# A change to a kernel

A Trainium2 kernel in Tile. Each change is traced through the code before it is run; then its result is given, and at the end why.

## The inputs

From the reference program:

~~~python
D_MODEL = 2048
BATCH = 1
SEQ = 512
DEPTH = 1
D_A = D_MODEL // 2
HEAD_SIZE = 64
N_HEADS_A = D_A // HEAD_SIZE
LORA_W = 64
LORA_A = 64
D_B = D_MODEL // 2
CONV_GROUPS = 16
CONV_WIDTH = 3
N_BRANCH = 2
RMS_EPS = 1e-6
GN_EPS = 64e-5
COLS_A = 3 * D_A + LORA_W + LORA_A
OFF_ZA = COLS_A
OFF_B = OFF_ZA + D_A
OFF_GATE = OFF_B + 4 * D_B
N_IN = OFF_GATE + N_BRANCH * D_MODEL
kernel_name = "hybrid_rwkv7_shortconv_gated_merge"
_drawn_inputs = setup_inputs
def setup_inputs(seed: int = 0) -> dict:
    key = jax.random.key(seed)
    ks = jax.random.split(key, 24)
    L, D = DEPTH, D_MODEL
    nrm = lambda k, s, sc: jax.random.normal(k, s, jnp.float32) * sc
    return {
        "x": nrm(ks[0], (BATCH, SEQ, D), 1.0),
        "c": nrm(ks[1], (BATCH, D), 1.0),
        "ada_w": nrm(ks[2], (L, D, 3 * D), 0.5 * D ** -0.5),
        "ada_b": nrm(ks[3], (L, 3 * D), 0.01),
        "pre_gain": 1.0 + nrm(ks[4], (L, D), 0.05),
        "post_gain": 1.0 + nrm(ks[5], (L, D), 0.05),
        "w_in": nrm(ks[6], (L, D, N_IN), D ** -0.5),
        "mu_shift": jax.random.uniform(ks[7], (L, COLS_A), jnp.float32),
        "w0": nrm(ks[8], (L, D_A), 1.0),
        "w2": nrm(ks[9], (L, LORA_W, D_A), 0.5 * LORA_W ** -0.5),
        "a0": nrm(ks[10], (L, D_A), 0.5),
        "a2": nrm(ks[11], (L, LORA_A, D_A), 0.5 * LORA_A ** -0.5),
        "k_k": 0.85 + nrm(ks[12], (L, D_A), 0.05),
        "k_a": 1.0 + nrm(ks[13], (L, D_A), 0.05),
        "r_k": nrm(ks[14], (L, N_HEADS_A, HEAD_SIZE), 0.1),
        "lnx_gain": 1.0 + nrm(ks[15], (L, D_A), 0.05),
        "lnx_bias": nrm(ks[16], (L, D_A), 0.01),
        "conv_w": nrm(ks[17], (L, CONV_WIDTH, D_B), CONV_WIDTH ** -0.5),
        "p_a": nrm(ks[18], (L, D_A, D), D_A ** -0.5),
        "p_b": nrm(ks[19], (L, D_B, D), D_B ** -0.5),
        "w_out": nrm(ks[20], (L, D, D), D ** -0.5),
    }
def setup_inputs(seed=0):
    import zlib
    import numpy as np
    out = dict(_drawn_inputs(seed))
    spreads = {}
    factors = {'ada_b': 4.421,
     'post_gain': 3.69,
     'w2': 3.985,
     'k_k': 36.959,
     'k_a': 4.656,
     'lnx_gain': 6.495,
     'lnx_bias': 51.062}
    for name, (base, spread) in spreads.items():
        noise = np.random.default_rng([zlib.crc32(name.encode()), seed]).standard_normal(out[name].shape)
        drawn = base * np.exp(spread * noise) if base else spread * noise
        out[name] = __import__('jax').numpy.asarray(drawn.astype(out[name].dtype))
    for name, factor in factors.items():
        out[name] = (out[name] * factor).astype(out[name].dtype)
    return out
~~~

## The kernel

This version passes the check below. Parts that the changes do not touch are left out, as marked.

~~~python
import math
from contextlib import ExitStack
import concourse.bass as bass
import concourse.tile as tile
from concourse import mybir
from concourse._compat import with_exitstack
F32 = mybir.dt.float32
F32R = mybir.dt.float32r
I32 = mybir.dt.int32
AF = mybir.ActivationFunctionType
ALU = mybir.AluOpType
PSUM = bass.MemoryType.PSUM
DRAM = bass.MemoryType.DRAM
P = 128
T = 512
D = 2048
KT = D // P
DA = 1024
NP = DA // P
NH = 2
HS = 64
C = 64
NC = T // C
HB = C // 2
RMS_EPS = 1e-6
GN_EPS = 64e-5
NQ = D // T
DECAY = math.exp(-0.5)
MAGIC = 0x5F3759DF
WAIT = dict(w=9.41, a=1.49, k=5.88, kk=8.64, g0=6.6, g=2.2, inv=52.0, p=1.8, y=1.8, t=1.08, z=1.0, u=1.6,
            s=3.0, n=13.0, b=12.0)
STEP = 0.66
URGENT = 3000
T_R, T_K, T_V, T_LORA, T_ZA, T_BG, T_CG, T_HB, T_ZB, T_GA, T_GB = 0, 8, 16, 24, 25, 33, 41, 49, 57, 65, 81
NT_IN = 97
PRM = {}
_n = 0
for _name, _w in (("c", 16), ("ab", 32), ("pre", 16), ("mu", 25), ("w0", 8), ("a0", 8), ("kk", 8), ("ka", 8),
                  ("rk", 8), ("lg", 8), ("lb", 8), ("cw", 24)):
    PRM[_name] = _n
    _n += _w
NPRM = _n
NY = 3
NYC = 8
NM = 42
NG = 4
BANKS = dict(mm=2, pg=2, pc=2, py=1, sm=1)
NR = 4
NTMP = 6
RAW = 4
GROUPS = ((0, 1), (1, 1), (2, 2), (4, 4), (8, 4), (12, 4))
NX = 3
NXY = 0
FIRST = (T_R, T_K, T_V, T_LORA) + tuple(t + i for i in range(NX) for t in (T_CG, T_HB, T_BG, T_ZB))
ND = 8
NPE = 1
LOOK = 3
NADA = 12
AHEAD = 2
KPOOL = 4
KREST = 8
PMOD = 2
PSH = 1
ACOL = 20.0
ASTEP = 7.5
AACC = 5.5
JLATE = 8
ALATE = 10.0
AMOD = 4.0
@with_exitstack
def trunk(ctx: ExitStack, tc: tile.TileContext, xT_d, x_d, prm_d, ada1_d, ada2_d, rows_d, w_d, lora_d, pa_d, pb_d,
          wo_d, out_d):
    nc = tc.nc
    V, A, G, TE, S = nc.vector, nc.scalar, nc.gpsimd, nc.tensor, nc.sync
    cst = ctx.enter_context(tc.tile_pool(name="cst", bufs=1))
    hp = ctx.enter_context(tc.tile_pool(name="hp", bufs=1))
    wp = ctx.enter_context(tc.tile_pool(name="wp", bufs=1))
    ev = ctx.enter_context(tc.tile_pool(name="ev", bufs=1))
    yp = ctx.enter_context(tc.tile_pool(name="yp", bufs=NY))
    dp = ctx.enter_context(tc.tile_pool(name="dp", bufs=2, space=DRAM))
    psp = ctx.enter_context(tc.tile_pool(name="psp", bufs=1, space=PSUM))
    def bank(tag, name, n=T):
        return psp.tile([P, T], F32, tag=tag, bufs=BANKS[tag], name=name)[:, 0:n]
    def yslot(name, dt=F32, pool=yp):
        return pool.tile([P, T], dt, tag="ys", name=name)
    prm = cst.tile([P, NPRM], F32, name="prm")
    A.dma_start(prm, prm_d)
    def pc(name, i, n=1):
        o = PRM[name] + i
        return prm[:, o:o + n]
    ident = cst.tile([P, P], F32, name="ident")
    G.memset(ident, 1.0)
    G.affine_select(ident, ident, [[-1, P]], ALU.is_equal, 0.0, base=0, channel_multiplier=1)
    ones = cst.tile([P, C], F32, name="ones")
    G.memset(ones, 1.0)
    hsum = ev.tile([P, T], F32, tag="cv", bufs=1, name="hsum")[:, 0:P]
# ... lines 97 to 99 left out
    hsumr = cst.tile([P, P], F32R, name="hsumr")
    V.tensor_copy(hsumr, hsum)
    gmask = cst.tile([P, P], F32, name="gmask")
    G.memset(gmask, 1.0)
    for r0 in (0, C):
        for c0, op in ((r0, ALU.is_gt), (C - r0, ALU.is_ge)):
            G.affine_select(gmask[r0:r0 + C, c0:c0 + C], gmask[r0:r0 + C, c0:c0 + C], [[1, C]], op, 0.0, base=0,
                            channel_multiplier=-1)
    twoid = cst.tile([P, C], F32, name="twoid")
    V.tensor_copy(twoid[0:C, :], ident[0:C, 0:C])
    V.tensor_copy(twoid[C:P, :], ident[C:P, C:P])
    omu = cst.tile([P, 25], F32, name="omu")
    V.tensor_scalar(omu, pc("mu", 0, 25), -1.0, 1.0, ALU.mult, ALU.add)
    hw0 = cst.tile([P, 16], F32, name="hw0")
    V.tensor_scalar(hw0, pc("w0", 0, 16), 0.5, None, ALU.mult)
    oka = cst.tile([P, 8], F32, name="oka")
    V.tensor_scalar(oka, pc("ka", 0, 8), -1.0, 1.0, ALU.mult, ALU.add)
    def hslot(name, dt=F32R):
        return hp.tile([P, T], dt, tag="h", bufs=2 * KT, name=name)
    hH, hL = [None] * KT, [None] * KT
    def rsqrt(y, s, u, it=3):
        V.tensor_scalar(y.bitcast(I32), s.bitcast(I32), 1, None, ALU.logical_shift_right)
        V.tensor_scalar(y.bitcast(I32), y.bitcast(I32), -1, MAGIC, ALU.mult, ALU.add)
        for _ in range(it):
            V.tensor_tensor(u, y, y, ALU.mult)
            V.scalar_tensor_tensor(u, u, -0.5, s, ALU.mult, ALU.mult)
            V.scalar_tensor_tensor(y, u, 1.5, y, ALU.add, ALU.mult)
    def split(H, L, src, eng=G):
        A.activation(H, src, AF.Copy)
        eng.tensor_tensor(L, src, H.bitcast(F32), ALU.subtract)
    def quarter(src, name):
        raw = wp.tile([P, 4, P], F32, tag="raw", bufs=RAW, name=f"raw_{name}")
        S.dma_start(raw, src)
        H = wp.tile([P, 4, P], F32R, tag="wH", bufs=4, name=f"wH_{name}")
        L = wp.tile([P, 4, P], F32R, tag="wL", bufs=4, name=f"wL_{name}")
        split(H, L, raw)
        return H, L
    def three(ps, wH, wL, xH, xL, start, stop):
        TE.matmul(ps, wH, xH, start=start, stop=False)
        TE.matmul(ps, wH, xL, start=False, stop=False)
        TE.matmul(ps, wL, xH, start=False, stop=stop)
    def product(ps, src, rH, rL, name):
        n = len(rH)
        for q in range(n // 4):
            H, L = quarter(src(q), f"{name}_{q}")
            for i in range(4):
                k = 4 * q + i
                three(ps, H[:, i, :], L[:, i, :], rH[k], rL[k], k == 0, k == n - 1)
# ... lines 148 to 169 left out
    def evac_z(ps, name):
        th = ev.tile([P, T], F32, tag="th", bufs=1, name=f"th_{name}")
        A.activation(th, ps, AF.Tanh, scale=0.5)
        o = yslot(name)
        V.scalar_tensor_tensor(o, th, 1.0, ps, ALU.add, ALU.mult)
        return o
    cs = cst.tile([P, KT], F32, name="cs")
# ... lines 177 to 181 left out
    gp = mixers.enter_context(tc.tile_pool(name="gp", bufs=1 + NX))
    for i in range(1 + NX):
        g4 = gp.tile([P, 4, T], F32, tag="Gm", name=f"firsts{i}")
        first.update({t: g4[:, k, :] for k, t in enumerate(FIRST[4 * i:4 * i + 4])})
    yb_s = dp.tile([NP, P, T], F32, tag="yb", bufs=1, name="yb_s")
    hold = {}
    def use_cg(i, ps):
        cg = ev.tile([P, T], F32, tag="cv", bufs=1, name=f"cg{i}")
        A.activation(cg, ps, AF.Copy)
        hold["cg", i] = cg
    def use_hb(i, ps):
        u = ev.tile([P, T], F32, tag="u", bufs=1, name=f"u{i}")
        V.tensor_tensor(u, ps, hold.pop(("cg", i)), ALU.mult)
        v = ev.tile([P, T], F32, tag="cv", bufs=1, name=f"cv{i}")
        A.activation(v, u, AF.Copy, scale=pc("cw", 16 + i))
        V.scalar_tensor_tensor(v[:, 1:T], u[:, 0:T - 1], pc("cw", 8 + i), v[:, 1:T], ALU.mult, ALU.add)
        V.scalar_tensor_tensor(v[:, 2:T], u[:, 0:T - 2], pc("cw", i), v[:, 2:T], ALU.mult, ALU.add)
        hold["cv", i] = v
    def use_bg(i, ps):
        V.tensor_tensor(hold["cv", i], ps, hold["cv", i], ALU.mult)
    def use_zb(i, ps):
        yb = evac_z(ps, f"yb{i}")
        V.scalar_tensor_tensor(yb, hold.pop(("cv", i)), 0.5, yb, ALU.mult, ALU.mult)
        S.dma_start(yb_s[i], yb)
    USES = ((T_CG, use_cg), (T_HB, use_hb), (T_BG, use_bg), (T_ZB, use_zb))
    with tc.tile_pool(name="ap", bufs=1) as ap:
# ... lines 208 to 210 left out
        cpad = ap.tile([P, KT, 32], F32, name="cpad")
        G.memset(cpad, 0.0)
        V.tensor_copy(cpad[:, :, 0:1], cs.unsqueeze(2))
        ab1 = ap.tile([P, KT], F32, name="ab1")
        V.tensor_scalar(ab1, pc("ab", KT, KT), 1.0, None, ALU.add)
        ada, accs, ready, found = {}, {}, set(), []
        def part(j, kk):
            return ada[j][kk // 4][:, kk % 4, :], cs[:, kk:kk + 1]
        def fetch(j):
            ada[j] = [ap.tile([P, 4, 2 * P], F32, tag="ada", bufs=NADA, name=f"ada{j}_{i}") for i in range(4)]
            for i in (2, 3, 0, 1):
                S.dma_start(ada[j][i], ada1_d[j][:, 4 * i:4 * i + 4, :])
        def columns(j):
# ... lines 224 to 232 left out
            acc = [ap.tile([P, 2 * P], F32, tag=f"acc{i}", bufs=3, name=f"acc{j}_{i}") for i in range(2 if nd else 1)]
# ... lines 234 to 245 left out
        def modulate(j):
            pm = bank("py", f"pm{j}", 2)
            for i in range(2):
                TE.matmul(pm[:, i:i + 1], accs[j][:, i * P:(i + 1) * P], ones[:, 0:1], start=True, stop=True)
            md = ap.tile([P, 2], F32, tag="md", bufs=2, name=f"md{j}")
            V.tensor_scalar(md[:, 1:2], pm[:, 1:2], ab1[:, j:j + 1], pc("pre", j), ALU.add, ALU.mult)
            V.tensor_tensor(md[:, 0:1], pm[:, 0:1], pc("ab", j), ALU.add)
            xs = ap.tile([P, T], F32, tag="t", bufs=3, name=f"xs{j}")
            V.scalar_tensor_tensor(xs, xT[j], md[:, 1:2], found[0], ALU.mult, ALU.mult)
            hH[j], hL[j] = hslot(f"hH{j}"), hslot(f"hL{j}")
            A.activation(hH[j], xs, AF.Identity, bias=md[:, 0:1])
            V.scalar_tensor_tensor(hL[j], xs, md[:, 0:1], hH[j].bitcast(F32), ALU.add, ALU.subtract)
# ... lines 258 to 260 left out
        def load():
# ... lines 262 to 265 left out
            raw = wp.tile([P, 4, P], F32, tag="raw", bufs=RAW, name=f"fraw{nm}")
# ... lines 267 to 271 left out
            H = wp.tile([P, 4, P], F32R, tag="wH", bufs=4, name=f"fH{nm}")
            L = wp.tile([P, 4, P], F32R, tag="wL", bufs=4, name=f"fL{nm}")
# ... lines 274 to 276 left out
        for _ in range(AHEAD):
# ... lines 278 to 280 left out
        def rms():
            pss = bank("py", "pss")
            for k in range(KT):
                sq = ap.tile([P, T], F32, tag="t", bufs=3, name=f"sq{k}")
# ... lines 285 to 287 left out
            sums = ap.tile([P, T], F32, tag="t", bufs=3, name="sums")
# ... lines 289 to 294 left out
            with tc.high_priority():
                ms = ap.tile([P, 3, 4], F32, name="ms")
                V.tensor_scalar(ms[:, 0], pst, 1.0 / (32 * D), RMS_EPS, ALU.mult, ALU.add)
                rsqrt(ms[:, 1], ms[:, 0], ms[:, 2])
                rsb = ap.tile([P, 4, P], F32, tag="t", bufs=3, name="rsb")
# ... lines 300 to 303 left out
                rstd = ap.tile([P, T], F32, name="rstd")
                V.tensor_copy(rstd, psr.rearrange("p a b -> p (a b)"))
                found.append(rstd)
        def firsts():
            for b, (k0, n, ts) in enumerate(blocks):
                H, L, at = loaded[b]
                load()
                for t in ts:
# ... lines 312 to 317 left out
                    if 0 < k0 <= KPOOL and FIRST.index(t) % PMOD < PSH:
                        s = ap.tile([P, T], F32, tag="s", bufs=2, name=f"fs{k0}_{t}")
# ... lines 320 to 362 left out
    thb = {}
    thb_s = dp.tile([max(NG, 1), P, T], F32, tag="thb", bufs=1, name="thb_s")
    ya_s = dp.tile([NP, P, T], F32, tag="ya", bufs=1, name="ya_s")
    with tc.tile_pool(name="rp", bufs=1) as rp:
        def tmp(name, dt=F32):
            return rp.tile([P, T], dt, tag="t", bufs=NTMP, name=name)
        def c3(t):
            return t.rearrange("p (c t) -> p c t", c=NC)
        def within(ps, w, H, L):
            TE.matmul(ps, w, H, start=True, stop=False)
            TE.matmul(ps, w, L, start=False, stop=True)
        def lerp(dst, ps, i):
            m = ev.tile([P, T], F32, tag="th", bufs=1, name=f"lm{i}")
            A.activation(m, ps, AF.Copy, scale=pc("mu", i))
            V.scalar_tensor_tensor(dst[:, 1:T], ps[:, 1:T], omu[:, i:i + 1], m[:, 0:T - 1], ALU.mult, ALU.add)
            V.tensor_scalar(dst[:, 0:1], ps[:, 0:1], omu[:, i:i + 1], None, ALU.mult)
        keep = rp.tile([P, NC // 2, C], F32, name="keep")
# ... lines 380 to 387 left out
        laH = [rp.tile([P, T], F32R, name=f"laH{i}") for i in range(2)]
        laL = rp.tile([P, T], F32R, name="laL")
        wz = rp.tile([P, 2, P], F32R, name="wz")
        halves = (slice(0, HS), slice(HS, P))
        for i, b in enumerate(halves):
            A.activation(laH[i][b, :], la[b, :], AF.Copy)
            G.tensor_tensor(laL[b, :], la[b, :], laH[i][b, :].bitcast(F32), ALU.subtract)
            A.activation(wz[halves[1 - i], i], ident[halves[1 - i], :], AF.Copy, scale=0.0)
            A.activation(laH[i][halves[1 - i], :], twin[halves[1 - i], :], AF.Copy)
        def lowrank(ps, w, i):
            TE.matmul(ps, w, laH[i], start=True, stop=False)
            TE.matmul(ps, wz[:, i], laL, start=False, stop=True)
        def small(name):
            return bank("sm", f"ps_{name}")
        def prepare(j, got, out):
            n = f"_{j}"
            wa = rp.tile([P, 2, P], F32R, tag="wa", name="wa" + n)
            raw = tmp("raw" + n).rearrange("p (a b c) -> p a b c", a=2, b=2)
            S.dma_start(raw[:, 0], lora_d[j])
            for i, b in enumerate(halves):
                o = halves[1 - i]
                A.activation(wa[b, i], raw[b, 0, i], AF.Copy)
                A.activation(wz[b, i], raw[b, 0, i], AF.Copy)
                A.activation(raw[o, 1, i].bitcast(F32R), raw[o, 0, i], AF.Copy)
                G.tensor_tensor(wa[o, i], raw[o, 0, i], raw[o, 1, i], ALU.subtract)
            yield 0, WAIT["w"]
            psw = small("w" + n)
            lowrank(psw, wa[:, 0], 0)
            lw = tmp("lw" + n)
# ... lines 417 to 419 left out
            for t0 in (0, T // 2):
                part = lw[:, t0:t0 + T // 2]
                V.tensor_tensor_scan(part, keep.rearrange("p c t -> p (c t)"), part, 0.0, ALU.mult, ALU.add)
            dec = rp.tile([P, NC, C + 1], F32, tag="dec", name="dec" + n)
            G.memset(dec[:, :, 0:1], 1.0)
            A.activation(dec[:, :, 1:C + 1], cum3, AF.Exp)
            A.activation(lw, lw, AF.Exp, scale=-1.0)
            end = rp.tile([P, NC], F32, tag="end", bufs=2, name="end" + n)
            A.activation(end.unsqueeze(2), dec[:, :, C:C + 1], AF.Copy)
            yield 0.5, WAIT["a"]
            psa = small("a" + n)
            lowrank(psa, wa[:, 1], 1)
            a = tmp("a" + n)
            A.activation(a, psa, AF.Tanh, bias=hw0[:, 8 + j:9 + j], scale=0.5)
            V.tensor_scalar(a, a, 0.5, 0.5, ALU.mult, ALU.add)
            while "k" not in got:
                yield 0, 0
            kr = got["k"]
            sq = tmp("sq" + n)
            A.activation(sq, kr, AF.Square, scale=pc("kk", j))
            sH, sL = tmp("sH" + n, F32R), tmp("sL" + n, F32R)
            split(sH, sL, sq)
            yield 0.5, WAIT["k"]
            psk = small("k" + n)
            within(psk, hsumr, sH, sL)
            V.tensor_scalar(sq, psk, 1e-24, None, ALU.max)
            kk = tmp("kk" + n)
            rsqrt(kk, sq, tmp("ku" + n))
            V.scalar_tensor_tensor(kk, kr, pc("kk", j), kk, ALU.mult, ALU.mult)
            u = tmp("u" + n)
            G.tensor_scalar(u, a, pc("ka", j), oka[:, j:j + 1], ALU.mult, ALU.add)
            V.tensor_tensor(kr, kr, u, ALU.mult)
            yield 0.5, WAIT["kk"]
            while "r" not in got or at["chunks"] < j - 1:
                yield 0, 0
            rr, vv = got["r"], got["v"]
            AR = rp.tile([P, NC, P], F32, tag="AR", bufs=2, name="AR" + n)
            BK = blocks_of(j)
            V.tensor_tensor(a, kk, a, ALU.mult)
            for h, b in enumerate(halves):
                o = halves[1 - h]
                V.scalar_tensor_tensor(AR[b, :, b], c3(kk)[b], -1.0, dec[b, :, 0:C], ALU.mult, ALU.mult)
                V.tensor_tensor(BK[b, :, 0, b], c3(a)[b], cum3[b], ALU.mult)
                V.tensor_tensor(AR[b, :, o], c3(rr)[b], dec[b, :, 1:C + 1], ALU.mult)
                V.tensor_tensor(BK[b, :, 1, b], c3(kr)[b], cum3[b], ALU.mult)
            V.scalar_tensor_tensor(kr, rr, pc("rk", j), kr, ALU.mult, ALU.mult)
            bHL = tmp("bH" + n, F32R), tmp("bL" + n, F32R)
            split(*bHL, kr)
            out.update(AR=AR, end=end, vpad=got["vpad"])
            at["ops"] = j + 1
            yield 0, WAIT["b"]
            while at["chunks"] < j:
                yield 0, 0
            psb = small("b" + n)
            within(psb, hsumr, *bHL)
            bon = rp.tile([P, T], F32, tag="bon", name="bon" + n)
            V.tensor_tensor(bon, psb, vv, ALU.mult)
            out.update(bon=bon)
            yield 0.5, 0.0
        BKs = [rp.tile([P, NC, 2, P], F32, name="BK0"), gp.tile([P, NC, 2, P], F32, tag="Gm", name="BK1")]
        GG = rp.tile([P, 2, NC, P], F32, name="GG0")
        XB = rp.tile([P, NC, P], F32, name="XB")
        SB = rp.tile([P, 2, P], F32, name="SB")
        UB = rp.tile([P, P], F32, name="UB")
        for z in (BKs[0], XB, SB, UB):
            G.memset(z, 0.0)
        rooms = {}
        def room_of(name, zero=False):
            if name not in rooms:
                rooms[name] = gp.tile([P, 2, NC, P], F32, tag="Gm", name=name)
                if zero:
                    G.memset(rooms[name], 0.0)
            return rooms[name][:, 0], rooms[name][:, 1]
        def blocks_of(j):
            if j == 1:
                G.memset(BKs[1], 0.0)
            return BKs[j % 2]
        def invert(j, AR, out, **_):
            n = f"_{j}"
            yield 0, WAIT["g0"]
            GB, GK = room_of("GG") if j % 2 else (GG[:, 0], GG[:, 1])
            BK = BKs[j % 2]
            for c0 in (0, 4):
                for i, g in enumerate((GB, GK)):
                    pg = four("pg", f"pg{n}_{c0}_{i}")
                    for k in range(4):
                        TE.matmul(pg[:, k, :], BK[:, c0 + k, i, :], AR[:, c0 + k, :], start=True, stop=True)
                    V.tensor_tensor(g[:, c0:c0 + 4, :], pg, gmask.unsqueeze(1).to_broadcast([P, 4, P]), ALU.mult)
                    yield 0.9, WAIT["g"]
            NB = NH * NC * 2
            s1 = dp.tile([NH * NC, 2, HB, HB], F32, tag="s1", name="s1" + n)
            blk = [[slice(h * C + b * HB, h * C + (b + 1) * HB) for b in range(2)] for h in range(NH)]
            for h in range(NH):
                for b in range(2):
                    S.dma_start(s1[h * NC:(h + 1) * NC, b].rearrange("q s t -> s q t"), GB[blk[h][b], :, blk[h][b]])
            Tt = rp.tile([P, NC * P], F32, tag="Tt", name="Tt" + n)
            Xt = rp.tile([P, NC * P], F32, tag="Xt", name="Xt" + n)
            wide = lambda t: t[0:NB].rearrange("p (a b) -> p a b", a=HB)
            part = lambda t, h: t[blk[h][1], 0:NC * HB].rearrange("p (c t) -> p c t", c=NC)
            TT, X = wide(Tt), wide(Xt)
            S.dma_start(TT, s1.rearrange("q b s t -> (q b) s t"))
            G.memset(X, 1.0)
            G.affine_select(X, X, [[-1, HB], [1, HB]], ALU.is_equal, 0.0, base=0, channel_multiplier=0)
            for s in range(HB - 1):
                m = HB - 1 - s
                w = rp.tile([P, 16 * 16], F32, tag="invt", name=f"invt{n}_{s}")
                wv = w[0:NB, 0:m * (s + 1)].rearrange("p (t j) -> p t j", t=m)
                V.tensor_tensor(wv, TT[:, s, s + 1:HB].unsqueeze(2).to_broadcast([NB, m, s + 1]),
                                X[:, s, 0:s + 1].unsqueeze(1).to_broadcast([NB, m, s + 1]), ALU.mult)
                V.tensor_tensor(X[:, s + 1:HB, 0:s + 1], X[:, s + 1:HB, 0:s + 1], wv, ALU.add)
            s2 = dp.tile([NH * NC, 2, HB, HB], F32, tag="s2", name="s2" + n)
            S.dma_start(s2.rearrange("q b t j -> (q b) t j"), X)
            A.activation(TT, X.rearrange("p t j -> p j t"), AF.Copy)
            s3 = dp.tile([NH * NC, 2, HB, HB], F32, tag="s3", name="s3" + n)
            S.dma_start(s3.rearrange("q b j t -> (q b) j t"), TT)
            for h in range(NH):
                for b in range(2):
                    S.dma_start(XB[blk[h][b], :, blk[h][b]], s2[h * NC:(h + 1) * NC, b].rearrange("q t j -> t q j"))
                S.dma_start(part(Tt, h), s3[h * NC:(h + 1) * NC, 1].rearrange("q j t -> j q t"))
            yield 0.5, WAIT["inv"]
            def lower(name, left, right):
                ps = [bank("pg", f"{name}{h}{n}", NC * HB).rearrange("p (c t) -> p c t", c=NC) for h in range(NH)]
                for c in range(NC):
                    for h in range(NH):
                        l, r = left(h, c), right(h, c)
                        row = h * C + (HB if name == "py" else 0)
                        TE.matmul(ps[h][blk[h][1], c, :], l, r, start=True, stop=True,
                                  tile_position=(row, h * C + HB))
                return ps
            ps = lower("pw", lambda h, c: GB[blk[h][0], c, blk[h][1]], lambda h, c: XB[blk[h][0], c, blk[h][0]])
            for h in range(NH):
                A.activation(part(Xt, h), ps[h][blk[h][1]], AF.Copy)
            yield 0.6, WAIT["p"]
            ps = lower("py", lambda h, c: part(Tt, h)[:, c, :], lambda h, c: part(Xt, h)[:, c, :])
            for h in range(NH):
                A.activation(XB[blk[h][1], :, blk[h][0]], ps[h][blk[h][1]], AF.Copy)
            out.update(GB=GB, GK=GK)
            yield 0.6, WAIT["y"]
        def four(tag, name):
            return bank(tag, name).rearrange("p (a b) -> p a b", a=4)
        def chunks(j, AR, GB, GK, bon, end, vpad, za, **_):
            n = f"_{j}"
            VB, YB = room_of("VY", True)
            Z, Kt = room_of("ZK")
            BK = BKs[j % 2]
            for c0 in (0, 4):
                cs4 = slice(c0, c0 + 4)
                for i in range(2):
# ... lines 568 to 570 left out
                    if i:
                        A.activation(Kt[:, cs4, :], pt, AF.Copy)
                    else:
                        for b in halves:
                            A.activation(GB[b, cs4, b], pt[b, :, b], AF.Copy)
                yield 0.9, WAIT["t"]
            for c0, m in ((0, 4), (4, 4), (8, 1)):
                pv = four("pg", f"pv{n}_{c0}")
                for k in range(m):
                    TE.transpose(pv[:, k, :], vpad[:, (c0 + k) * C:(c0 + k + 2) * C], ident)
                for h, b in enumerate(halves):
                    k0, k1 = max(c0 + h - 1, 0), min(c0 + m + h - 1, NC)
                    if k0 < k1:
                        w0 = k0 + 1 - h - c0
                        A.activation(VB[b, k0:k1, b], pv[b, w0:w0 + k1 - k0, b], AF.Copy)
                yield 0.12 * m, WAIT["t"]
            at["turned"] = j + 1
            turned.add(j)
            for c0 in (0, 4):
                pz = four("pg", f"pz{n}_{c0}")
                for k in range(4):
                    TE.matmul(pz[:, k, :], XB[:, c0 + k, :], GB[:, c0 + k, :], start=True, stop=True)
                A.activation(Z[:, c0:c0 + 4, :], pz, AF.Copy)
                yield 0.9, WAIT["z"]
            yt = tmp("yt" + n).rearrange("p (c v) -> p c v", c=NC)
            for c in range(NC):
                if c % 4 == 0:
                    p1, p2 = four("pc", f"p1{n}_{c}"), four("py", f"p2{n}_{c}")
                o1, o2 = p1[:, c % 4, :], p2[:, c % 4, :]
                S0, S1 = SB[:, c % 2, :], SB[:, (c + 1) % 2, :]
# ... lines 601 to 603 left out
                for b in halves:
                    A.activation(UB[b, b], o1[b, b], AF.Copy)
                if 0 < c < NC - 1:
                    A.activation(S1, S0, AF.Copy, scale=end[:, c:c + 1])
                yield 0.45, WAIT["u"]
                if c < NC - 1:
                    TE.matmul(o2, Kt[:, c, :], VB[:, c, :], start=True, stop=False)
                TE.matmul(o2, Z[:, c, :], UB, start=(c == NC - 1), stop=True)
                if c < NC - 1:
                    for b in halves:
                        e = end[b, c:c + 1]
                        if c:
                            V.scalar_tensor_tensor(S1[b, b], o2[b, b], e, S1[b, b], ALU.mult, ALU.add)
                        else:
                            V.tensor_scalar(S1[b, b], o2[b, b], e, None, ALU.mult)
                if c % 4 == 3:
                    for h in range(NH):
                        b, o = halves[h], halves[1 - h]
                        A.activation(yt[o, c - 3:c + 1, :], p1[o, :, b], AF.Copy)
                        V.tensor_tensor(yt[o, c - 3:c + 1, :], p2[o, :, b], yt[o, c - 3:c + 1, :], ALU.add)
                yield 0.45, WAIT["s"]
            st = rp.tile([P, 4, NC], F32, tag="st", name="st" + n)
            m, s, rs, ru = (st[:, i, :] for i in range(4))
            V.tensor_reduce(m, yt, mybir.AxisListType.X, ALU.add)
            V.tensor_scalar(m, m, 1.0 / HS, None, ALU.mult)
            V.tensor_tensor(yt, yt, m.unsqueeze(2).to_broadcast([P, NC, C]), ALU.subtract)
            sq = tmp("ysq" + n).rearrange("p (c v) -> p c v", c=NC)
            A.activation(sq, yt, AF.Square)
            V.tensor_reduce(s, sq, mybir.AxisListType.X, ALU.add)
            V.tensor_scalar(s, s, 1.0 / HS, GN_EPS, ALU.mult, ALU.add)
            rsqrt(rs, s, ru)
            for h in range(NH):
                b, o = halves[h], halves[1 - h]
                V.tensor_tensor(YB[o, :, b], yt[o], rs[o].unsqueeze(2).to_broadcast([C, NC, C]), ALU.mult)
            yield 0.0, WAIT["n"]
            yps = small("y" + n)
            for c in range(NC):
                TE.matmul(yps[:, c * C:(c + 1) * C], YB[:, c, :], twoid, start=True, stop=True)
            y = tmp("y" + n)
            A.activation(y, yps, AF.Identity, bias=pc("lb", j), scale=pc("lg", j))
            G.tensor_tensor(y, y, bon, ALU.add)
            yield 1.8, 0.0
            while j not in za:
                yield 0, 0
            z = za[j]
            V.scalar_tensor_tensor(y, y, 0.5, z, ALU.mult, ALU.mult)
            S.dma_start(ya_s[j], y)
        def col(t, name, use, k0=0):
            ps = bank("mm", f"ps_{name}")
            for q in range(k0 // 4, KT // 4):
                H, L = quarter(w_d[t, q], f"{name}_{q}")
                for i in range(4):
                    k = 4 * q + i
                    three(ps, H[:, i, :], L[:, i, :], hH[k], hL[k], k == k0, k == KT - 1)
                    if k < KT - 1:
                        yield
            with tc.high_priority(offset=URGENT // 2):
                use(ps)
            yield
        za, rkv, ops = {}, [dict() for _ in range(NP)], [dict() for _ in range(NP)]
        def use_rkv(j, t, ps):
            if t // NP == 2:
                pad = rp.tile([P, T + 2 * C], F32, tag="v", bufs=2, name=f"v{t}")
                d = pad[:, C:C + T]
            else:
                d = rp.tile([P, T], F32, tag="rk", bufs=2, name=f"rk{t}")
            lerp(d, ps, t)
            if t // NP == 2:
                G.memset(pad[:, 0:C], 0.0)
                G.memset(pad[:, C + T:], 0.0)
                rkv[j]["vpad"] = pad
            rkv[j]["rkv"[t // NP]] = d
        def use_conv(i, t, f, ps):
            if i < NX:
                V.tensor_tensor(first[t], ps, first[t], ALU.add)
                ps = first[t]
            f(i, ps)
            if NXY <= i < NX and f is use_zb:
                at["extra"] += 1
        def use_za(j, ps):
            za[j] = evac_z(ps, f"za{j}")
        def use_gb(j, ps):
            th = yslot(f"thb{j}")
            A.activation(th, ps, AF.Tanh, scale=0.5)
            S.dma_start(thb_s[j], th)
            thb[j] = True
        for t in (T_K, T_V, T_R):
            use_rkv(0, t, first[t])
        triples = [(j, t) for j in range(1, NP) for t in (T_K, T_V, T_R)]
        convs = [(t + i, f, i) for i in list(range(NXY, NX)) + list(range(NXY)) + list(range(NX, NP)) for t, f in USES]
        gates = list(range(NP))
        early = list(range(NG))
        turned, begun = set(), {0}
        at = {"ops": 0, "inv": 0, "chunks": 0, "extra": 0, "turned": 0}
        def room(j):
            return at["ops"] >= j and (j < NR - 2 or j - (NR - 2) in turned)
        def main():
            while triples or convs or gates or early:
                if triples and at["extra"] == NX - NXY and (triples[0][1] != T_K or room(triples[0][0])):
                    j, t = triples.pop(0)
                    begun.add(j)
                    yield from col(t + j, f"c{t + j}", lambda ps: use_rkv(j, t + j, ps))
                elif gates and gates[0] <= at["chunks"] + (0 if convs else 1):
                    j = gates.pop(0)
                    yield from col(T_ZA + j, f"c{T_ZA + j}", lambda ps: use_za(j, ps))
                elif convs:
                    t, f, i = convs.pop(0)
                    yield from col(t, f"c{t}", lambda ps: use_conv(i, t, f, ps), KREST if i < NX else 0)
                elif early:
                    j = early.pop(0)
                    yield from col(T_GB + j, f"c{T_GB + j}", lambda ps: use_gb(j, ps))
                else:
                    yield True
        def side(name, behind, make):
            for j in range(NP):
                while not behind(j):
                    yield 0, 0
                yield from make(j)
                at[name] = j + 1
        drive(main(), [
            [side("chunks", lambda j: at["inv"] > j and "bon" in ops[j], lambda j: chunks(j, za=za, **ops[j])),
             0.0, URGENT],
            [side("inv", lambda j: at["ops"] > j,
                  lambda j: invert(j, out=ops[j], **ops[j])), 0.0, 0],
            [side("ops", lambda j: j in begun, lambda j: prepare(j, rkv[j], ops[j])), 0.0, 0]])
    mixers.close()
    with tc.tile_pool(name="mp", bufs=1) as mp, tc.tile_pool(name="yc", bufs=NYC) as yc:
        def mslot(name, dt=F32):
            return mp.tile([P, T], dt, tag="ms", bufs=NM, name=name)
        def gated(j, tg, p_d, yH, yL, name):
            if name == "b" and j in thb:
                th = ev.tile([P, T], F32, tag="th", bufs=1, name=f"th_{name}{j}")
                S.dma_start(th, thb_s[j])
            else:
                ps1 = bank("mm", f"pg_{name}{j}")
                product(ps1, lambda q: w_d[tg + j, q], hH, hL, f"g{name}{j}")
                th = ev.tile([P, T], F32, tag="th", bufs=1, name=f"th_{name}{j}")
                A.activation(th, ps1, AF.Tanh, scale=0.5)
            ps2 = bank("pg", f"py_{name}{j}")
            product(ps2, lambda q: p_d[j, q], yH, yL, f"p{name}{j}")
            return th, ps2
        bHL = [(mslot(f"bH{i}", F32R), mslot(f"bL{i}", F32R)) for i in range(NP)]
        for i in range(NP):
            yb = yslot(f"yb{i}", pool=yc)
            S.dma_start(yb, yb_s[i])
            split(*bHL[i], yb, V)
        bH, bL = zip(*bHL)
        gg = [mslot(f"gg{n}") for n in range(NQ)]
        onesr = mp.tile([P, P], F32R, name="onesr")
        for i in range(2):
            V.tensor_copy(onesr[:, i * C:(i + 1) * C], ones)
        def gate_part(n, kk):
            sl = slice(n * T, (n + 1) * T)
            row = yslot(f"gr{n}_{kk}", pool=yc)
            S.dma_start(row, ada2_d[kk, :, sl])
            if kk:
                V.scalar_tensor_tensor(gg[n], row, cs[:, kk:kk + 1], gg[n], ALU.mult, ALU.add)
            else:
                V.tensor_scalar(gg[n], row, cs[:, 0:1], None, ALU.mult)
        def gate_row(n):
            sl = slice(n * T, (n + 1) * T)
            pg = bank("pg", f"pgate{n}")
            gH, gL = yslot(f"gH{n}", F32R, yc), yslot(f"gL{n}", F32R, yc)
            split(gH, gL, gg[n], V)
            TE.matmul(pg, onesr, gH, start=True, stop=False)
            TE.matmul(pg, onesr, gL, start=False, stop=True)
            for i, op in ((0, ALU.add), (1, ALU.mult)):
                row = yslot(f"row{n}_{i}", pool=yc)
                S.dma_start(row, rows_d[i:i + 1, sl].to_broadcast([P, T]))
                V.tensor_tensor(gg[n], gg[n] if i else pg, row, op)
        mr = [None] * KT
        for i, j in enumerate(list(range(NG, KT)) + list(range(NG))):
            th, ps2 = gated(j, T_GB, pb_d, bH, bL, "b")
            mr[j] = mslot(f"m{j}")
            V.scalar_tensor_tensor(mr[j], th, 1.0, ps2, ALU.add, ALU.mult)
            if i < 13:
                for e in range(5 * i, min(5 * i + 5, 64)):
                    gate_part(e // KT, e % KT)
            else:
                gate_row(i - 13)
        gate_row(3)
        aH, aL = [], []
        for i in range(NP):
            ya = ev.tile([P, T], F32, tag=("cv", "u")[i % 2], bufs=1, name=f"ya{i}")
            S.dma_start(ya, ya_s[i])
            H = yslot(f"aH{i}", F32R, yc)
            L = yslot(f"aL{i}", F32R) if i < NY else mslot(f"aL{i}", F32R)
            split(H, L, ya, V)
            aH.append(H)
            aL.append(L)
        mH, mL = [], []
        for j in range(KT):
            th, ps2 = gated(j, T_GA, pa_d, aH, aL, "a")
            V.scalar_tensor_tensor(th, th, 1.0, ps2, ALU.add, ALU.mult)
            m = ev.tile([P, T], F32, tag="u", bufs=1, name=f"mm{j}")
            G.tensor_tensor(m, th, mr[j], ALU.add)
            H, L = mslot(f"mH{j}", F32R), mslot(f"mL{j}", F32R)
            A.activation(H, m, AF.Copy, scale=0.5)
            V.scalar_tensor_tensor(L, m, 0.5, H.bitcast(F32), ALU.mult, ALU.subtract)
            mH.append(H)
            mL.append(L)
        o = [[None] * NQ for _ in range(4)]
        ssq = cst.tile([P, 4, NQ], F32, name="ssq")
        def wo(n, k, last):
            raw = mslot(f"wo{n}_{k}") if last else wp.tile([P, T], F32, tag="raw", bufs=RAW, name=f"wo{n}_{k}")
            S.dma_start(raw, wo_d[k, :, n * T:(n + 1) * T])
            if last:
                H, L = hslot(f"oH{k}"), hslot(f"oL{k}")
            else:
                H = wp.tile([P, T], F32R, tag="wH", bufs=4, name=f"oH{n}_{k}")
                L = wp.tile([P, T], F32R, tag="wL", bufs=4, name=f"oL{n}_{k}")
            split(H, L, raw, V if last else G)
            return H, L
        def osum(i, n, ps):
            sq = ev.tile([P, T], F32, tag="th", bufs=1, name=f"osq{i}_{n}")
            A.activation(sq, ps, AF.Square, accum_out=ssq[:, i, n:n + 1])
        def omm(ps, i, k, W):
            m0 = slice(i * P, (i + 1) * P)
            three(ps, mH[k][:, m0], mL[k][:, m0], W[0], W[1], k == 0, k == KT - 1)
        for n in range(NQ - 1):
            tags = ("pc", "pc", "py", "sm") if n % 2 == 0 else ("mm", "mm", "pg", "pg")
            pso = [bank(tags[i], f"po{n}_{i}") for i in range(4)]
            for k in range(KT):
                W = wo(n, k, False)
                for i in range(4):
                    omm(pso[i], i, k, W)
            for i in range(4):
                o[i][n] = yslot(f"o{i}_{n}", pool=yc if n < 2 else yp)
                osum(i, n, pso[i])
                V.tensor_tensor(o[i][n], pso[i], gg[n], ALU.mult)
        Ws = [wo(NQ - 1, k, True) for k in range(KT)]
        for i in range(4):
            rs = cst.tile([P, 4], F32, tag="rs", bufs=2, name=f"ors{i}")
            V.tensor_reduce(rs[:, 0:1], ssq[:, i, 0:NQ - 1], mybir.AxisListType.X, ALU.add)
            V.tensor_scalar(rs[:, 0:1], rs[:, 0:1], D * RMS_EPS, None, ALU.add)
            xr = [mslot(f"xr{i}_{n}") for n in range(NQ)]
            for n in range(NQ):
                S.dma_start(xr[n], x_d[i * P:(i + 1) * P, n * T:(n + 1) * T])
            ps = bank(("mm", "pg")[i % 2], f"pl{i}")
            for k in range(KT):
                omm(ps, i, k, Ws[k])
            osum(i, NQ - 1, ps)
            og = ev.tile([P, T], F32, tag=("u", "cv")[i % 2], bufs=1, name=f"ol{i}")
            A.activation(og, ps, AF.Copy)
            G.tensor_tensor(og, og, gg[NQ - 1], ALU.mult)
            V.tensor_scalar(rs[:, 1:2], ssq[:, i, NQ - 1:NQ], rs[:, 0:1], 1.0 / D, ALU.add, ALU.mult)
            rsqrt(rs[:, 2:3], rs[:, 1:2], rs[:, 3:4])
            A.activation(o[i][0], o[i][0], AF.Copy, scale=rs[:, 2:3])
            G.tensor_tensor(xr[0], o[i][0], xr[0], ALU.add)
            o[i][NQ - 1] = og
            for n in (1, 2, 3, 0):
                if n:
                    V.scalar_tensor_tensor(xr[n], o[i][n], rs[:, 2:3], xr[n], ALU.mult, ALU.add)
                S.dma_start(out_d[i * P:(i + 1) * P, n * T:(n + 1) * T], xr[n])
_INS = ["xT", "x", "prm", "ada1", "ada2", "rows", "w", "lora", "pa", "pb", "wo"]
def _lay(x, c, ada_w, ada_b, pre_gain, post_gain, w_in, mu_shift, w0, w2, a0, a2, k_k, k_a, r_k, lnx_gain, lnx_bias,
         conv_w, p_a, p_b, w_out):
    import numpy as np
    def cols(v):
        return np.asarray(v).reshape(-1, P).T
    def quarters(w):
        w = np.asarray(w)
        k, n = w.shape
        return w.reshape(k // T, 4, P, n // P, P).transpose(3, 0, 2, 1, 4)
    ada = np.asarray(ada_w)[0]
    ab = np.asarray(ada_b)[0]
    return {
# ... lines 871 to 878 left out
        "lora": np.stack([np.tile(np.asarray(v)[0], (2, 1)).reshape(P, NP, P) for v in (w2, a2)], axis=2).transpose(
# ... lines 880 to 884 left out
def kernel(**inputs):
# ... lines 886 to 893 left out
    for name in _INS:
        a = _np.ascontiguousarray(laid[name])
        arrays[f"in_{name}_dram"] = a
        args.append(nc.dram_tensor(f"in_{name}_dram", a.shape, _mybir.dt.from_np(a.dtype), kind="ExternalInput").ap())
    args.append(nc.dram_tensor("out_0_dram", (T, D), _mybir.dt.float32, kind="ExternalOutput").ap())
# ... lines 899 to 903 left out
~~~

## The check

Each version is built for the chip and then run in the instruction-level simulator with its race detector on. The run must end, and the outputs must be finite and agree with the reference within bounds. A version can fail by a data race, a semaphore race, a deadlock, NaN or inf, wrong values, a read of memory that it has not written, or a refusal by the build. The simulator fills memory that was never written with NaN and refuses most reads of bytes that still belong to an earlier tile. Tile gives a tile its slot at its first write; tiles of one tag take their slots in the order in which the code first writes them, while other ready work may be reordered; a deadlock over slots is found when the kernel is built.

## Change 1, to the kernel above

~~~diff
--- before.py
+++ after.py
@@ -27,8 +27,8 @@
 NQ = D // T
 DECAY = math.exp(-0.5)
 MAGIC = 0x5F3759DF
-WAIT = dict(w=9.41, a=1.49, k=5.88, kk=8.64, g0=6.6, g=2.2, inv=52.0, p=1.8, y=1.8, t=1.08, z=1.0, u=1.6,
-            s=3.0, n=13.0, b=12.0)
+WAIT = dict(w=9.41, a=1.49, k=5.88, kk=8.64, g0=9.5, g=2.2, inv=54.0, p=1.8, y=1.8, t=1.08, z=1.0, u=1.6,
+            s=3.2, n=17.0, b=12.0)
 STEP = 0.66
 URGENT = 3000
 T_R, T_K, T_V, T_LORA, T_ZA, T_BG, T_CG, T_HB, T_ZB, T_GA, T_GB = 0, 8, 16, 24, 25, 33, 41, 49, 57, 65, 81
@@ -43,10 +43,10 @@
 NY = 3
 NYC = 8
 NM = 42
-NG = 4
+NG = 10
 BANKS = dict(mm=2, pg=2, pc=2, py=1, sm=1)
 NR = 4
-NTMP = 6
+NTMP = 7
 RAW = 4
 GROUPS = ((0, 1), (1, 1), (2, 2), (4, 4), (8, 4), (12, 4))
 NX = 3
@@ -468,11 +468,9 @@
             out.update(AR=AR, end=end, vpad=got["vpad"])
             at["ops"] = j + 1
             yield 0, WAIT["b"]
-            while at["chunks"] < j:
-                yield 0, 0
             psb = small("b" + n)
             within(psb, hsumr, *bHL)
-            bon = rp.tile([P, T], F32, tag="bon", name="bon" + n)
+            bon = rp.tile([P, T], F32, tag="bon", bufs=2, name="bon" + n)
             V.tensor_tensor(bon, psb, vv, ALU.mult)
             out.update(bon=bon)
             yield 0.5, 0.0
@@ -512,30 +510,29 @@
             for h in range(NH):
                 for b in range(2):
                     S.dma_start(s1[h * NC:(h + 1) * NC, b].rearrange("q s t -> s q t"), GB[blk[h][b], :, blk[h][b]])
-            Tt = rp.tile([P, NC * P], F32, tag="Tt", name="Tt" + n)
-            Xt = rp.tile([P, NC * P], F32, tag="Xt", name="Xt" + n)
-            wide = lambda t: t[0:NB].rearrange("p (a b) -> p a b", a=HB)
-            part = lambda t, h: t[blk[h][1], 0:NC * HB].rearrange("p (c t) -> p c t", c=NC)
-            TT, X = wide(Tt), wide(Xt)
-            S.dma_start(TT, s1.rearrange("q b s t -> (q b) s t"))
-            G.memset(X, 1.0)
-            G.affine_select(X, X, [[-1, HB], [1, HB]], ALU.is_equal, 0.0, base=0, channel_multiplier=0)
+            M = rp.tile([P, NC * P], F32, tag="M", name="M" + n)
+            wide = lambda r: M[r:r + NB].rearrange("p (a b) -> p a b", a=HB)
+            part = lambda i, h: M[blk[h][1], i * NC * HB:(i + 1) * NC * HB].rearrange("p (c t) -> p c t", c=NC)
+            X, XT = wide(0), wide(C)
+            S.dma_start(X, s1.rearrange("q b s t -> (q b) s t"))
+            G.memset(M[0:NB, 0:NC * P:HB + 1], 1.0)
             for s in range(HB - 1):
                 m = HB - 1 - s
                 w = rp.tile([P, 16 * 16], F32, tag="invt", name=f"invt{n}_{s}")
                 wv = w[0:NB, 0:m * (s + 1)].rearrange("p (t j) -> p t j", t=m)
-                V.tensor_tensor(wv, TT[:, s, s + 1:HB].unsqueeze(2).to_broadcast([NB, m, s + 1]),
+                V.tensor_tensor(wv, X[:, s, s + 1:HB].unsqueeze(2).to_broadcast([NB, m, s + 1]),
                                 X[:, s, 0:s + 1].unsqueeze(1).to_broadcast([NB, m, s + 1]), ALU.mult)
                 V.tensor_tensor(X[:, s + 1:HB, 0:s + 1], X[:, s + 1:HB, 0:s + 1], wv, ALU.add)
+            G.affine_select(X, X, [[1, HB], [-1, HB]], ALU.is_ge, 0.0, base=0, channel_multiplier=0)
             s2 = dp.tile([NH * NC, 2, HB, HB], F32, tag="s2", name="s2" + n)
             S.dma_start(s2.rearrange("q b t j -> (q b) t j"), X)
-            A.activation(TT, X.rearrange("p t j -> p j t"), AF.Copy)
+            V.tensor_copy(XT, X.rearrange("p t j -> p j t"))
             s3 = dp.tile([NH * NC, 2, HB, HB], F32, tag="s3", name="s3" + n)
-            S.dma_start(s3.rearrange("q b j t -> (q b) j t"), TT)
+            S.dma_start(s3.rearrange("q b j t -> (q b) j t"), XT)
             for h in range(NH):
                 for b in range(2):
                     S.dma_start(XB[blk[h][b], :, blk[h][b]], s2[h * NC:(h + 1) * NC, b].rearrange("q t j -> t q j"))
-                S.dma_start(part(Tt, h), s3[h * NC:(h + 1) * NC, 1].rearrange("q j t -> j q t"))
+                S.dma_start(part(1, h), s3[h * NC:(h + 1) * NC, 1].rearrange("q j t -> j q t"))
             yield 0.5, WAIT["inv"]
             def lower(name, left, right):
                 ps = [bank("pg", f"{name}{h}{n}", NC * HB).rearrange("p (c t) -> p c t", c=NC) for h in range(NH)]
@@ -548,9 +545,9 @@
                 return ps
             ps = lower("pw", lambda h, c: GB[blk[h][0], c, blk[h][1]], lambda h, c: XB[blk[h][0], c, blk[h][0]])
             for h in range(NH):
-                A.activation(part(Xt, h), ps[h][blk[h][1]], AF.Copy)
+                A.activation(part(0, h), ps[h][blk[h][1]], AF.Copy)
             yield 0.6, WAIT["p"]
-            ps = lower("py", lambda h, c: part(Tt, h)[:, c, :], lambda h, c: part(Xt, h)[:, c, :])
+            ps = lower("py", lambda h, c: part(1, h)[:, c, :], lambda h, c: part(0, h)[:, c, :])
             for h in range(NH):
                 A.activation(XB[blk[h][1], :, blk[h][0]], ps[h][blk[h][1]], AF.Copy)
             out.update(GB=GB, GK=GK)
@@ -636,7 +633,7 @@
                 b, o = halves[h], halves[1 - h]
                 V.tensor_tensor(YB[o, :, b], yt[o], rs[o].unsqueeze(2).to_broadcast([C, NC, C]), ALU.mult)
             yield 0.0, WAIT["n"]
-            yps = small("y" + n)
+            yps = bank("pc", "y" + n)
             for c in range(NC):
                 TE.matmul(yps[:, c * C:(c + 1) * C], YB[:, c, :], twoid, start=True, stop=True)
             y = tmp("y" + n)
@@ -646,8 +643,9 @@
             while j not in za:
                 yield 0, 0
             z = za[j]
-            V.scalar_tensor_tensor(y, y, 0.5, z, ALU.mult, ALU.mult)
-            S.dma_start(ya_s[j], y)
+            V.scalar_tensor_tensor(z, y, 0.5, z, ALU.mult, ALU.mult)
+            if j < NP - 1:
+                S.dma_start(ya_s[j], z)
         def col(t, name, use, k0=0):
             ps = bank("mm", f"ps_{name}")
             for q in range(k0 // 4, KT // 4):
@@ -771,23 +769,30 @@
                 row = yslot(f"row{n}_{i}", pool=yc)
                 S.dma_start(row, rows_d[i:i + 1, sl].to_broadcast([P, T]))
                 V.tensor_tensor(gg[n], gg[n] if i else pg, row, op)
+        def gate_parts(n):
+            for _ in range(n):
+                if parts:
+                    e = parts.pop(0)
+                    gate_part(e // KT, e % KT)
+                    if e % KT == KT - 1:
+                        gate_row(e // KT)
+        parts = list(range(NQ * KT))
         mr = [None] * KT
         for i, j in enumerate(list(range(NG, KT)) + list(range(NG))):
+            early = j in thb
             th, ps2 = gated(j, T_GB, pb_d, bH, bL, "b")
             mr[j] = mslot(f"m{j}")
             V.scalar_tensor_tensor(mr[j], th, 1.0, ps2, ALU.add, ALU.mult)
-            if i < 13:
-                for e in range(5 * i, min(5 * i + 5, 64)):
-                    gate_part(e // KT, e % KT)
-            else:
-                gate_row(i - 13)
-        gate_row(3)
+            gate_parts(1 if early else 4)
         aH, aL = [], []
         for i in range(NP):
-            ya = ev.tile([P, T], F32, tag=("cv", "u")[i % 2], bufs=1, name=f"ya{i}")
-            S.dma_start(ya, ya_s[i])
+            if i < NP - 1:
+                ya = ev.tile([P, T], F32, tag=("cv", "u")[i % 2], bufs=1, name=f"ya{i}")
+                S.dma_start(ya, ya_s[i])
+            else:
+                ya = za[i]
             H = yslot(f"aH{i}", F32R, yc)
-            L = yslot(f"aL{i}", F32R) if i < NY else mslot(f"aL{i}", F32R)
+            L = yslot(f"aL{i}", F32R) if i < NY - 1 else mslot(f"aL{i}", F32R)
             split(H, L, ya, V)
             aH.append(H)
             aL.append(L)
@@ -802,6 +807,7 @@
             V.scalar_tensor_tensor(L, m, 0.5, H.bitcast(F32), ALU.mult, ALU.subtract)
             mH.append(H)
             mL.append(L)
+            gate_parts(4)
         o = [[None] * NQ for _ in range(4)]
         ssq = cst.tile([P, 4, NQ], F32, name="ssq")
         def wo(n, k, last):
~~~

### Trace

1. The hunks in order.
 - `WAIT`: schedule numbers g0, inv, s and n.
 - `NG` 4 to 10: size of DRAM `thb_s`, list `early`, order of the b loop. `NTMP` 6 to 7: tag "t" of `rp`.
 - `prepare`: the wait on `at["chunks"] < j` goes, and tag "bon" gets 2 slots.
 - `invert`: `Tt` and `Xt` become one tile `M`, with X on partitions 0:32, XT on 64:96 and `part(i, h)` on 32:64 and 96:128.
 - `chunks`: the `y` product moves from bank "sm" to "pc". The result goes into `z` (pool `yp`), with no DMA for j = 7.
 - Merge phase: `gate_parts` pops from a list of 64, 1 or 4 per b iteration; `za[7]` is split directly; `aL` takes two `yp` slots instead of three; the a loop also calls `gate_parts(4)`. Tags: "ys" of `yc`, "pg", "ms".

2. Space in `rp`. `Tt` and `Xt` were 1024 fp32 each, 4096 bytes per partition each, and `M` is 4096. One more "t" slot is 2048 and one more "bon" slot is 2048. The sum is -4096 + 2048 + 2048 = 0. Space closes.

3. Is the in-place inverse right? `X` is loaded from `s1`, which carries the diagonal blocks of GB masked by `gmask` with `is_gt`: entry [s, t] survives only for t > s, and the rest is zero. `M[0:NB, 0:NC*P:HB+1]` names 0, 33, ..., 1023, which is 32 elements, the diagonal.
 Trip s=0: m=31, `X[:, 0, 1:32]` is the upper row, `X[:, 0, 0:1]` is 1, and the sum goes to rows 1:32, column 0. Trip s=15: columns 0:16 of rows 16:32. Trip s=30: row 31, columns 0:31. Every write has row > column, so the upper half stays the original N, as `TT` did. The later `affine_select` keeps t - j >= 0, which is the lower triangle with its diagonal. This closes on values.

4. Do the four regions of `M` collide? `blk[0][1]` is 32:64 and `blk[1][1]` is 96:128, columns 0:256 for i=0 and 256:512 for i=1. X is 0:32 and XT is 64:96. They are disjoint. `part(1, h)` is written by the DMA from `s3` and `part(0, h)` by the activation from `pw`, both before the `py` products read them. The products' rows 32 and 96 match `row = h * C + HB`. Both inputs of `wv` start in quadrant 0, so the two-quadrant hazard does not arise. `V.tensor_copy(XT, ...)` has one SBUF input and moves to another quadrant start, which the Trainium skill's Vector page does not list as a hang: its condition needs two SBUF tensor inputs.

5. `bon`. Without the removed wait, bon j can be written while chunks j-1 still reads bon j-1. Two slots hold both. An earlier guard, `at["chunks"] < j - 1`, remains, so chunks j-2 is already emitted before bon j. This closes.

6. `y` in "pc". In `chunks`, p1 at c=0, p1 at c=4 and y take two slots in order. y waits for p1 of c=0, read into `yt` at c=3. y is emitted before the next j's p1, since `side` runs j after j. This closes.

7. `za`. `z` becomes the output in place, and it is read before it is written by one instruction. `za[7]` lives in a `yp` slot until its split, and `yp` has NY = 3. `aL0` and `aL1` take the other two. `aL2` to `aL7` are six "ms" tiles. At a-loop j, mr[j] is last read before mH[j] is written, so live "ms" tiles after j are 4 gg + 6 aL + (15 - j) mr + 2(j + 1) = 27 + j, which is 42 at j=15 and equals NM. This closes.

8. Where do the gate parts fall? `early` is ten columns, and `main` drains them, so j = 0 to 9 are in `thb`. The b loop runs j = 10 to 15 first: 6 x 4 = 24 parts. Then j = 0 to 9 run with 1 each: 10 parts. The total is 34, e = 0 to 33. `gate_row(0)` and `gate_row(1)` have been emitted at e=15 and e=31. Thirty parts remain, and they are emitted in the a loop: e=34..37 after j=0, 38..41 after j=1, 42..45 after j=2, 46..49 after j=3. `gate_row(2)` follows e=47, inside j=3. The old code finished all 64 parts and all four rows before any `aH` existed.

9. Which slots do those parts need? `row = yslot(f"gr{n}_{kk}", pool=yc)` needs a "ys" slot of `yc`, and `NYC = 8` is unchanged. Just before the a loop, `H = yslot(f"aH{i}", F32R, yc)` is written for i = 0 to 7: eight tiles in eight slots. When is an aH released? `gated(j, T_GA, pa_d, aH, aL, "a")` reads every aH in `product` for every j, 0 to 15. So no aH is released until the product of j=15. `gr2_2` (e=34) is the ninth "ys" tile and can be written only after `py_a15` has been accumulated.

10. Is that merely a delay? It would be if nothing in the a loop needed the gate parts. But `gate_row(2)` does `pg = bank("pg", f"pgate{n}")`, and `gated` does `ps2 = bank("pg", f"py_{name}{j}")`. Tiles of one tag are first written in code order. In tag "pg" the order is py_a0, py_a1, py_a2, py_a3, pgate2, py_a4, ..., py_a7, pgate3, py_a8, ..., py_a15.
 The first write of pgate2 is `TE.matmul(pg, onesr, gH, ...)`, which needs `gH`, split from `gg[2]`, which needs e=34 to 47. `gH` and `gL` need `yc` slots as well.

11. The cycle: py_a4 comes after pgate2 (tag order of "pg"); pgate2 comes after gr2_2 (data through gg[2]); gr2_2 comes after the release of an aH (eight slots full); that release comes after py_a15, which comes after py_a4. Could another order avoid it? Reordering other ready work does not help: gr2_2 cannot precede the aH writes within its tag, and the eight aH tiles hold all eight slots, so no "ys" slot of `yc` is left over. The cycle stands on every schedule.

12. Weighing. The in-place inverse, the bon overlap, the bank move and the retained za close. The deferred gate parts do not: they need `yc` slots that eight aH tiles hold for the whole a loop, while the same loop's "pg" banks queue behind pgate2. The forecast is a slot deadlock found when the kernel is built, ahead of any run. Left-out `drive` and `chunks` lines do not bear on this cycle, whose lines are all printed.

Verdict before the run: it deadlocks (chance of passing: 5 in 100).

### Result

The version deadlocked.

~~~text
DeadlockException: Deadlock detected!
Tile gr2_2_11772 (needed by I-11773, InstDMACopy from kernel.py::756) is waiting for a slot of tag 'ys' of pool 'yc' (bufs=8); all of that tag's slots are held by aH0_11609, aH1_11615, aH2_11621, aH3_11627, aH4_11633, aH5_11639, aH6_11645, aH7_11649.
Tile th_a5_12394 (needed by I-12395, InstActivation from kernel.py::739) is waiting for a slot of tag 'th' of pool 'ev' (bufs=1); all of that tag's slots are held by th_a4_12263.
Tile wH_ga6_0_12455 (needed by I-12457, InstActivation from kernel.py::128) is waiting for a slot of tag 'wH' of pool 'wp' (bufs=4); all of that tag's slots are held by wH_pa4_0_12268, wH_pa4_1_12286, wH_pa5_0_12399, wH_pa5_1_12417.
Tile raw_pa6_0_12528 (needed by I-12529, InstDMACopy from kernel.py::132) is waiting for a slot of tag 'raw' of pool 'wp' (bufs=4); all of that tag's slots are held by raw_ga6_0_12453, raw_ga6_1_12471, raw_ga6_2_12489, raw_ga6_3_12507.
If the tiles on a line above must be live at the same time, raise bufs= for their tag or give some of them another tag.
  line 905, in kernel: with _tile.TileContext(nc) as tc:
~~~

## Trying a fix

Steps 9 to 11 found it: `gr2_2` waits for a 'ys' slot of `yc` (bufs=8) held by `aH0` to `aH7`; the 'th', 'wH' and 'raw' lines follow behind. Deferred `row`, `gH` and `gL` can take slots outside `yc`; "ms" has spare ones and keeps the deferral.

~~~diff
--- before.py
+++ after.py
@@ -753,5 +753,5 @@
         def gate_part(n, kk):
             sl = slice(n * T, (n + 1) * T)
-            row = yslot(f"gr{n}_{kk}", pool=yc)
+            row = mslot(f"gr{n}_{kk}")
             S.dma_start(row, ada2_d[kk, :, sl])
             if kk:
@@ -762,10 +762,10 @@
             sl = slice(n * T, (n + 1) * T)
             pg = bank("pg", f"pgate{n}")
-            gH, gL = yslot(f"gH{n}", F32R, yc), yslot(f"gL{n}", F32R, yc)
+            gH, gL = mslot(f"gH{n}", F32R), mslot(f"gL{n}", F32R)
             split(gH, gL, gg[n], V)
             TE.matmul(pg, onesr, gH, start=True, stop=False)
             TE.matmul(pg, onesr, gL, start=False, stop=True)
             for i, op in ((0, ALU.add), (1, ALU.mult)):
-                row = yslot(f"row{n}_{i}", pool=yc)
+                row = mslot(f"row{n}_{i}")
                 S.dma_start(row, rows_d[i:i + 1, sl].to_broadcast([P, T]))
                 V.tensor_tensor(gg[n], gg[n] if i else pg, row, op)
~~~

Gate tiles then never queue behind an `aH`. In the b loop "ms" holds at most 16 bH/bL, 16 mr, 3 gg and 3 short-lived tiles: 38 of 42. The last parts fall after j=7, where 27 + 7 + 3 = 37. Code order within "ms" therefore always finds a slot, and no pool grows. The remaining risk is a fault in the earlier changed phases, such as a race or wrong values, that the build stop hid. Chance of passing: 85 in 100.

The patched version passed the check.

The run confirms the cure: the deferred gate parts stay in the a loop, with no cycle over slots and no count raised; the patched version was not run on a chip. The patch gives up the separate pool: gate tiles now share the 42 "ms" slots with `mr`, `mH`, `mL` and part of `aL`, in code order. The three edits passed together, so none is proven alone.

## Why change 1 failed

The rule is that tiles of one tag are first written in code order, and that a slot is freed only after its tile's last use, which for each `aH` here is its last read. In the kernel before the change all 64 parts and all four gate rows were emitted before any `aH`, so no gate tile could wait for an operand of the a loop.

On a chip. The build stops while the instructions are being ordered, so no program exists and nothing reaches a chip.

The trace in hindsight. Steps 8 to 11 decided it, and their counts match the message's tile and holders. Step 6 is sound, and the deadlock never concerned it: y's products read `YB`, which is made from `yt` after both p1 tiles have been read out. Step 7's sum counts `gg[3]` from the first trip, though e = 48, after j = 3, is its first write. Its 42 at j = 15 also counts the six `aL` tiles, which are last read by the products of `py_a15`, before `mH15` is written; the peak is 41, after j = 14, and the tag still fits. Step 9 puts the release slightly late: `aH0` is last read by the first three matmuls of `py_a15`, not by its last ones; the cycle is the same. Step 5 rests on the printed guard `at["chunks"] < j - 1` and step 6 on the code order inside `chunks`, of which lines 568 to 570 and 601 to 603 are left out; the patched version keeps both edits and passes.

To carry over. When work that takes slots of a tag is moved into a loop whose operands hold all that tag's slots to the last trip, check whether a tile queued inside the loop, such as a PSUM bank of a shared tag, waits for that work.
